# A change to a kernel

A Trainium2 kernel in raw Bass for eight cores. Each change is traced through the code before it is run; then its result is given, and at the end why.

## The inputs

From the reference program:

~~~python
D_MODEL = 1024
BATCH = 1
SEQ = 512
DEPTH = 1
DEC_BATCH = 1
DEC_SEQ = 32
PAST_LEN = 1024
CHUNK = 64
EPS = 1e-6
H_A = 8
Q_LORA = 384
KV_LORA = 256
NOPE = 64
ROPE = 32
V_A = 64
ROPE_THETA = 10000.0
Q_BLOCK = 128
MLA_SCALE = (NOPE + ROPE) ** -0.5
H_B = 8
DH_B = 64
BAND_PREV = 8
BAND = (BAND_PREV + 1) * CHUNK
WINDOW_B = BAND_PREV * CHUNK
REL_CLIP = 256
BAND_SCALE = DH_B ** -0.5
PEER_HEADS = 8
N_KEYS = 128
N_EXPERTS = N_KEYS * N_KEYS
D_KEY = 256
TOPK = 16
PEER_BLOCK = 128
PLE_DIM = 256
IN_SPLITS = (Q_LORA, KV_LORA, ROPE, H_B * DH_B, H_B * DH_B, H_B * DH_B, D_MODEL, D_MODEL)
IN_COLS = sum(IN_SPLITS)
kernel_name = "hybrid_mla_band_peer_stream_step"
_drawn_inputs = setup_inputs
def setup_inputs(seed: int = 0) -> dict:
    key = jax.random.key(seed)
    ks = iter(jax.random.split(key, 40))
    nrm = lambda shape, s=1.0: jax.random.normal(next(ks), shape, jnp.float32) * s
    gain = lambda shape: 1.0 + nrm(shape, 0.05)
    wb = min(WINDOW_B, PAST_LEN)
    return {
        "x_prompt": nrm((BATCH, SEQ, D_MODEL)),
        "x_sample": nrm((DEC_BATCH, DEC_SEQ, D_MODEL)),
        "cache_latent": nrm((DEPTH, DEC_BATCH, PAST_LEN, KV_LORA)),
        "cache_krope": nrm((DEPTH, DEC_BATCH, PAST_LEN, ROPE)),
        "cache_band_k": nrm((DEPTH, DEC_BATCH, wb, H_B, DH_B)),
        "cache_band_v": nrm((DEPTH, DEC_BATCH, wb, H_B, DH_B)),
        "p_prompt": nrm((DEPTH, BATCH, SEQ, PLE_DIM)),
        "p_sample": nrm((DEPTH, DEC_BATCH, DEC_SEQ, PLE_DIM)),
        "g_mix": gain((DEPTH, D_MODEL)),
        "w_in": nrm((DEPTH, D_MODEL, IN_COLS), D_MODEL ** -0.5),
        "g_q_lora": gain((DEPTH, Q_LORA)),
        "g_kv_lora": gain((DEPTH, KV_LORA)),
        "w_uq": nrm((DEPTH, Q_LORA, H_A * (NOPE + ROPE)), Q_LORA ** -0.5),
        "w_uk": nrm((DEPTH, KV_LORA, H_A, NOPE), KV_LORA ** -0.5),
        "w_uv": nrm((DEPTH, KV_LORA, H_A, V_A), KV_LORA ** -0.5),
        "rel_bias": nrm((DEPTH, H_B, 2 * REL_CLIP + 1), 0.1),
        "w_a_proj": nrm((DEPTH, H_A * V_A, D_MODEL), (H_A * V_A) ** -0.5),
        "w_b_proj": nrm((DEPTH, H_B * DH_B, D_MODEL), (H_B * DH_B) ** -0.5),
        "w_out": nrm((DEPTH, D_MODEL, D_MODEL), D_MODEL ** -0.5),
        "g_ffn": gain((DEPTH, D_MODEL)),
        "w_query": nrm((DEPTH, D_MODEL, PEER_HEADS * D_KEY), D_MODEL ** -0.5),
        "sub_keys": nrm((DEPTH, PEER_HEADS, 2, N_KEYS, D_KEY // 2), (D_KEY // 2) ** -0.5),
        "expert_u": nrm((DEPTH, N_EXPERTS, D_MODEL), D_MODEL ** -0.5),
        "expert_v": nrm((DEPTH, N_EXPERTS, D_MODEL), 0.5),
        "g_ple": gain((DEPTH, D_MODEL)),
        "w_ple_gate": nrm((DEPTH, D_MODEL, D_MODEL), D_MODEL ** -0.5),
        "w_ple_proj": nrm((DEPTH, PLE_DIM, D_MODEL), PLE_DIM ** -0.5),
        "g_final": gain((D_MODEL,)),
    }
def setup_inputs(seed=0):
    import zlib
    import numpy as np
    out = dict(_drawn_inputs(seed))
    spreads = {}
    factors = {'g_q_lora': 4.268, 'rel_bias': 3.13, 'g_ple': 6.317}
    for name, (base, spread) in spreads.items():
        noise = np.random.default_rng([zlib.crc32(name.encode()), seed]).standard_normal(out[name].shape)
        drawn = base * np.exp(spread * noise) if base else spread * noise
        out[name] = __import__('jax').numpy.asarray(drawn.astype(out[name].dtype))
    for name, factor in factors.items():
        out[name] = (out[name] * factor).astype(out[name].dtype)
    return out
~~~

## The kernel

This version passes the check below. Parts that the changes do not touch are left out, as marked.

~~~python
from contextlib import ExitStack
import numpy as np
import concourse.bass as bass
from concourse import mybir
F32 = mybir.dt.float32
F32R = mybir.dt.float32r
U32 = mybir.dt.uint32
ALU = mybir.AluOpType
ACT = mybir.ActivationFunctionType
AXX = mybir.AxisListType.X
AXXY = mybir.AxisListType.XY
CORES = 8
P = 128
D = 1024
KD = D // P
SEQ, SAMP, PAST = 512, 32, 1024
T = SEQ + SAMP
H2 = T // 2
CH = SEQ // CORES
OS = SAMP // CORES
R = CH + OS
OWN = SEQ - CH
QL, KVL, NOPE, ROPE = 384, 256, 64, 32
HEADS, PAIRS = 8, 4
NQ, NC = QL // P, KVL // P
LATW = KVL + 2 * ROPE
LATU = KVL + ROPE
LATQ = LATU // 4
MLA_SCALE = float(NOPE + ROPE) ** -0.5
BAND_SCALE = 0.125
# ... lines 31 to 37 stand in the diff
EPS = 1e-6
TT = 5
KB = PAST // P + 1
# ... lines 41 to 43 left out
SLOTS, SLOT = 5, 4096
C_IDENT, C_ONES, C_IOTA, C_PAIR, C_PAIRS, C_EPS, C_END = 0, 128, 256, 272, 400, 404, 405
G_MIX, G_Q, G_PLE, G_FFN, G_END = 0, 8, 11, 19, 27
PANELS = [("latent", 1), ("bk", 3), ("cq", 2), ("gate0", 4), ("up", 0), ("gate1", 1), ("bq", 2), ("gate2", 4), ("gate3", 1),
          ("bv", 0), ("mla_cache", 2), ("uv_bias", 4), ("band_cache", 3), ("a_proj", 1), ("b_proj", 0), ("out0", 2),
          ("out1", 4), ("query0", 1), ("query1", 3), ("query2", 0), ("query3", 2), ("ple0", 4)]
SLOT_OF = dict(PANELS)
# ... lines 51 to 57 left out
SAMPLE_UNIT = 3
# ... lines 59 to 66 left out
def schedule():
# ... lines 68 to 75 left out
    for u, first, end in ((1, 0, 8), (2, 9, 19), (3, 19, 30), (4, 31, 42)):
        for j in range(ROUTE_PARTS):
            beside[first + j * (end - first) // ROUTE_PARTS].append(("part", u, j))
    first = items.index((SAMPLE_UNIT + 1, 0))
# ... lines 80 to 92 left out
def accumulate(nc, out, pairs):
    n = len(pairs)
    for j, (lhs, rhs) in enumerate(pairs):
        last = nc.tensor.matmul(out, lhs, rhs, start=j == 0, stop=j == n - 1)
    return last
def layer(nc, d):
    with ExitStack() as outer:
        named = {}
        def S(name):
            if name not in named:
                named[name] = outer.enter_context(nc.semaphore(name))
            return named[name]
        def sb(c, name, shape, dtype=F32):
            return c.enter_context(nc.sbuf_tensor(name, shape, dtype))
        ps = outer.enter_context(nc.psum_tensor("banks", [P, 8, 512], F32))
        with ExitStack() as c:
            ring = sb(c, "ring", [P, SLOTS, SLOT])
        ring_low = sb(outer, "ring_low", [P, SLOTS, SLOT], F32R)
        const = sb(outer, "const", [P, C_END])
# ... lines 112 to 114 left out
        small = sb(outer, "small", [P, 72])
        spare = sb(outer, "spare", [1, 8])
        with ExitStack() as c:
# ... lines 118 to 129 left out
            prob = sb(c, "prob", [P, PAIRS, SEQ])
# ... lines 131 to 137 left out
            bandK = sb(c, "bandK", [P, PAIRS, T])
# ... lines 139 to 144 left out
            cTs = sb(c, "cTs", [P, NC, SAMP])
            kr4 = sb(c, "kr4", [P, TT, P])
            krT = sb(c, "krT", [P, SEQ])
            krS = sb(c, "krS", [P, MLAK])
            mask = sb(c, "mask", [P, SEQ])
            block_of = sb(c, "block_of", [P, PAIRS])
            qrP = sb(c, "qrP", [P, 2, CH])
            qrS = sb(c, "qrS", [P, SR])
            qlP = sb(c, "qlP", [P, NC, HEADS, CH])
            qlS = sb(c, "qlS", [P, NC, HEADS, OS])
            qbT = sb(c, "qbT", [P, PAIRS, CH])
# ... lines 156 to 163 stand in the diff
                oL = sb(late, "oL", [P, NC, HEADS, R])
            def in_place(tile, shape, letters):
                flat = tile.rearrange(f"p {letters} -> p ({letters})") if letters else tile
                return flat[:, 0:shape[0] * shape[1]].rearrange("p (c t) -> p c t", c=shape[0])
# ... lines 168 to 171 left out
        with ExitStack() as c:
# ... lines 173 to 189 left out
            total = sb(c, "total", [P, 2])
# ... lines 191 to 215 left out
        def slot_in(name):
            before = [n for n, s in PANELS[1:] if s == SLOT_OF[name]]
            return S(f"slot_in{SLOT_OF[name]}"), 16 * (before.index(name) + 1)
        def panel(name, k, n, first=0):
            return ring[:, SLOT_OF[name], first:first + k * n].rearrange("p (k n) -> p k n", k=k)
        latw = panel("latent", KD, LATU)
        x_in = [panel(name, 2, T, first) for name, first in X_SLOTS]
        uqn, uqr = panel("up", NQ, 512), panel("up", NQ, 512, 1536)
        ukT = panel("up", PAIRS, KVL, 3072)
# ... lines 225 to 231 stand in the diff
        items = [s[1:] for s in steps if s[0] == "pick"]
        sr = slice(CH, R)
# ... lines 234 to 242 left out
        def columns(bank, n, width=R):
# ... lines 244 to 246 left out
        def unit_rows(j):
            return P if j < PAIRS else SR
# ... lines 249 to 252 left out
        with nc.Block("layer") as block:
            @block.sync
            def _(sp):
                def load(tile, name, sem):
                    sp.dma_start(tile, d[name]).then_inc(S(sem), 16)
                def load_panel(name):
                    before = [n for n, s in PANELS if s == SLOT_OF[name]]
# ... lines 260 to 267 stand in the diff
                    sp.dma_start(x_in[i], d["xT"][:, 2 * i:2 * i + 2, :]).then_inc(S(f"x_in{i}"), 16)
                    cut = slice(2 * i, 2 * i + 2)
                    sp.dma_start(latw[:, cut, :], latent_rows[:, cut, 0:LATU]).then_inc(S(f"x_in{i}"), 16)
                load(const[:, :], "consts", "const_in")
# ... lines 272 to 276 left out
                sp.wait_ge(S("squared"), KD)
                sp.wait_ge(S("high_ready"), KD)
                sp.wait_ge(S("tail_ready"), KD)
                sp.wait_ge(S("low_ready"), KD)
                for name in ("up", "gate1", "bq"):
                    load_panel(name)
                load(krS[:, 0:PAST], "cache_krT", "tables_in")
                load(mask[:, :], "mask", "tables_in")
# ... lines 285 to 290 stand in the diff
                sp.wait_ge(S("krope_ready"), 1)
                sp.dma_start(d["o_krope"][0:CH, :], kr4[CH:P, 3, 0:ROPE]).then_inc(S("own_out"), 16)
                sp.dma_start(d["o_krope"][CH:R, :], kr4[0:OS, 4, 0:ROPE]).then_inc(S("own_out"), 16)
                sp.dma_start(d["o_kept"], d["band_kept"]).then_inc(S("results_out"), 16)
                for name in ("mla_cache", "uv_bias", "band_cache", "a_proj"):
                    load_panel(name)
                sp.wait_ge(S("bandK_in"), 2 * PAIRS)
                sp.dma_start(d["o_bk"], bandK[:, :, OWN:OWN + R]).then_inc(S("own_out"), 16)
                sp.wait_ge(S("bandV_in"), TT + 3)
                sp.dma_start(d["o_bv"][0:CH, :], bandV[CH:P, 3, :]).then_inc(S("own_out"), 16)
                sp.dma_start(d["o_bv"][CH:R, :], bandV[0:OS, 4, :]).then_inc(S("own_out"), 16)
# ... lines 302 to 307 left out
                sp.wait_ge(S("prob_turned"), 2 * PAIRS)
                sp.wait_ge(S("own_out"), 16 * 7)
# ... lines 310 to 315 left out
                sp.wait_ge(S("sample_y_ready"), 1)
                sp.dma_start(d["o_y"][sr, :], y_sample[sr, :]).then_inc(S("results_out"), 16)
                sp.wait_ge(S("y_ready"), 1)
                for n in range(2):
                    sp.dma_start(d["o_y"][0:CH, HALF * n:HALF * (n + 1)], y2[CH * n:CH * (n + 1), :]).then_inc(S("results_out"), 16)
                sp.wait_ge(S("results_out"), 64)
            @block.gpsimd
            def _(pool):
                nc.gpsimd.memset(lat[:, 4, :], 0.0).then_inc(S("pool_step"), 1)
                nc.gpsimd.memset(qbS[:, :], 0.0).then_inc(S("pool_step"), 1)
                pool.wait_ge(S("pool_step"), 2)
                nc.gpsimd.memset(block_of[:, :], 0.0).then_inc(S("pool_step"), 1)
                pool.wait_ge(S("pool_step"), 3)
# ... lines 329 to 334 stand in the diff
                    nc.gpsimd.tensor_scalar(h_tail[:, c, :], x_of(c)[:, OWN:T], gain[:, G_MIX + c:G_MIX + c + 1], None, ALU.mult
                                            ).then_inc(S("tail_ready"), 1)
                for n, name in ((2, "bk"), (4, "bv")):
# ... lines 338 to 340 left out
                    nc.gpsimd.tensor_tensor(low(name)[:, W_CUT:KD, :], panel(name, KD, 512)[:, W_CUT:KD, :],
                                            w_high[:, W_CUT:KD, :].bitcast(F32), ALU.subtract).then_inc(S("tail_ready"), 1)
                pool.wait_ge(S("tables_in"), 16 * 3)
                pool.wait_ge(S("bandV_out"), TT)
                nc.gpsimd.tensor_tensor(xgT[:, :, :], xT[:, :, :], gain[:, G_FFN:G_FFN + KD].unsqueeze(2).to_broadcast([P, KD, R]),
                                        ALU.mult).then_inc(S("pool_step"), 1)
                pool.wait_ge(S("hfT_in"), KD)
                pool.wait_ge(S("own_out"), 16 * 7)
                nc.gpsimd.memset(qTS[:, :, :], 0.0).then_inc(S("pool_step"), 1)
                nc.gpsimd.tensor_copy(spread[:, :, :].rearrange("p c (a t) -> p c a t", t=OS),
                                      hfT[:, :, CH:R].unsqueeze(2).to_broadcast([P, KD, SR, OS])).then_inc(S("pool_step"), 1)
# ... lines 352 to 360 left out
            def _(pe):
                def await_panel(name):
                    pe.wait_ge(*slot_in(name))
                def turned(out, tile, n):
                    return nc.tensor.transpose(out, tile, const[0:n, C_IDENT:C_IDENT + n])
# ... lines 366 to 508 left out
                turned(ps[:, 7, NC * SAMP:(NC + 1) * SAMP], kr4[0:SAMP, 4, :], SAMP).then_inc(S("c_turned"), 1)
# ... lines 510 to 521 left out
                for j in range(PAIRS):
                    two = slice(2 * j, 2 * j + 2)
                    for f in range(NC):
                        nc.tensor.matmul(ps[:, MLA_BANK[j], :], qlP[:, f, two, :].rearrange("p h t -> p (h t)"), cT[:, f, :],
                                         start=f == 0, stop=False)
                for j in range(PAIRS):
# ... lines 528 to 535 stand in the diff
                    last.then_inc(S("prob_turned"), 1)
# ... lines 537 to 555 stand in the diff
                    turn_prob(j, 5 + j % 2)
                pe.wait_ge(S("bandV_in"), TT + 3)
                for j in range(PAIRS):
                    if j == 2:
                        pe.wait_ge(S("mla_exp"), 5)
                    for hh in range(2):
# ... lines 562 to 577 stand in the diff
                    for a in range(4):
                        nc.tensor.matmul(ps[32 * a:32 * a + SR, 6, 0:KVL], probTS[:, 2 * a + k, :], mc[:, 2 * a + k, :],
                                         start=k == 0, stop=k == 1 and a > 0)
                nc.tensor.matmul(ps[0:SR, 6, 0:KVL], probTS[0:SAMP, KB - 1, :], lat[0:SAMP, 4, 0:KVL], start=False, stop=True
                                 ).then_inc(S("sample_mixed"), 1)
                prompt_mix(1)
                pe.wait_ge(S("oS_in"), 1)
                for f in range(NC):
# ... lines 586 to 600 stand in the diff
                    last = accumulate(nc, ps[r, 5, (hd // 2) * R:(hd // 2 + 1) * R],
                                      [(uv[:, f, hd * 64:(hd + 1) * 64], oL[:, f, hd, :]) for f in range(NC)])
                last.then_inc(S("oA_out"), 1)
                for j in range(2, PAIRS):
# ... lines 605 to 615 stand in the diff
                    r = slice(64 * (hd % 2), 64 * (hd % 2) + 64)
                    last = accumulate(nc, ps[r, 7, (hd // 2) * CH:(hd // 2 + 1) * CH],
# ... lines 618 to 623 stand in the diff
                                 ).then_inc(S("sample_mixed"), 1)
                await_panel("a_proj")
# ... lines 626 to 631 stand in the diff
                        for p in range(PAIRS):
                            last = turned(ps[:, 5, p * P:(p + 1) * P], oS[:, p * P:(p + 1) * P], P)
                        last.then_inc(S("oS_turned"), 1)
                await_panel("b_proj")
# ... lines 636 to 643 left out
                await_panel("out0")
                await_panel("out1")
# ... lines 646 to 655 left out
                def rows_in(sample):
                    if not sample:
                        pe.wait_ge(S("x_ready"), 4)
                    for c in range(KD // 2):
                        for n in range(2):
# ... lines 661 to 663 left out
                                out, rows = ps[64 * n:64 * n + 64, 0, c * P:(c + 1) * P], xT[:, 4 * n + c, 0:CH]
                            nc.tensor.matmul(out, rows, const[:, C_IDENT:C_IDENT + P], start=c == 0, stop=False)
# ... lines 666 to 672 stand in the diff
                            last = nc.tensor.matmul(out, spread[:, c, :], ident, start=True, stop=True)
                        else:
# ... lines 675 to 687 left out
                def query_of(j):
                    await_panel(f"query{j}")
# ... lines 690 to 810 left out
            def _(act):
                def copy(out, src, sem, scale=1.0):
                    nc.scalar.activation(out, src, ACT.Copy, scale=scale).then_inc(S(sem), 1)
                count = [0]
                def done(ins):
                    count[0] += 1
                    ins.then_inc(S("scalar_step"), 1)
                def after():
                    act.wait_ge(S("scalar_step"), count[0])
# ... lines 820 to 850 left out
                for t in range(TT):
# ... lines 852 to 855 left out
                    else:
                        for a in range(4):
                            r = slice(32 * a, 32 * a + SAMP)
                            part = nc.scalar.activation(lat[0:SAMP, t, LATQ * a:LATQ * (a + 1)], ps[r, 2 + t, 0:LATQ], ACT.Copy,
                                                        scale=rcol[r, t:t + 1])
# ... lines 861 to 879 left out
                for i in (0, 2):
                    act.wait_ge(S("qlat_out"), i + 1)
                    for tile, cols, sem in ((qlP, slice(0, CH), "qlP_in"), (qlS, slice(CH, R), "qlS_in")):
# ... lines 883 to 892 left out
                act.wait_ge(*slot_in("bv"))
                act.wait_ge(S("bandK_out"), 2 * PAIRS)
                for cut in (slice(0, W_CUT), slice(W_CUT, KD)):
                    nc.scalar.activation(w_high[:, cut, :], panel("bv", KD, 512)[:, cut, :], ACT.Copy).then_inc(S("high_ready"), 1)
# ... lines 897 to 904 left out
                for a in range(4):
                    copy(bandV[0:SAMP, TT - 1, a * P:(a + 1) * P], quarter[32 * a:32 * a + SAMP, :], "bandV_in")
                for j in range(PAIRS):
# ... lines 908 to 929 stand in the diff
                    act.wait_ge(S("o_out"), f + 1)
                    copy(oL[:, f, :, 0:CH], ps[:, 4 + f, :].rearrange("p (h t) -> p h t", h=HEADS), "oL_in")
# ... lines 932 to 934 left out
                copy(probT[:, :, 0:P], ps[:, 2, :].rearrange("p (b r) -> p b r", b=4), "probT_even_in")
                act.wait_ge(S("oA_out"), 1)
# ... lines 937 to 942 stand in the diff
                def sample_step(j):
                    if j in (1, 7):
# ... lines 945 to 948 left out
                        nc.scalar.activation(small[sr, roots:roots + 1], small[sr, sums:sums + 1], ACT.Sqrt,
                                             bias=const[sr, C_EPS:C_EPS + 1], scale=1.0 / D).then_inc(S("sample_rooted"), 1)
                    if j == 5:
                        act.wait_ge(S("sample_inverted"), 4)
                        act.wait_ge(S("sample_gate_out"), 1)
                        for a in range(4):
                            r = slice(32 * a, 32 * a + OS)
                            nc.scalar.activation(gate_sample[sr, 2 * P * a:2 * P * (a + 1)], ps[r, 4, 0:2 * P], ACT.Sigmoid,
                                                 scale=small[r, 45:46]).then_inc(S("sample_gate_in"), 1)
# ... lines 958 to 961 left out
                for step in steps:
                    j = step[1]
                    if step[0] == "query_copy":
# ... lines 965 to 971 stand in the diff
                        n = routed_rows(j)
                        act.wait_ge(S("route_scored"), j + 1)
# ... lines 974 to 1025 left out
            def _(dve):
                tensor_tensor, tensor_scalar, tensor_copy = nc.vector.tensor_tensor, nc.vector.tensor_scalar, nc.vector.tensor_copy
                count = [0]
                def done(ins):
                    count[0] += 1
                    ins.then_inc(S("vector_step"), 1)
                def after():
                    dve.wait_ge(S("vector_step"), count[0])
# ... lines 1034 to 1105 left out
                tensor_tensor(qrP[:, :, :], turned_q[:, 0, :, 0:CH], turned_q[:, 1, :, 0:CH], ALU.add).then_inc(S("qrope_ready"), 1)
                done(tensor_tensor(turned_q[:, 0, :, CH:R], turned_q[:, 0, :, CH:R], turned_q[:, 1, :, CH:R], ALU.add))
                after()
                dve.wait_ge(S("pool_step"), 7)
# ... lines 1110 to 1114 left out
                for i in (1, 3):
                    dve.wait_ge(S("qlat_out"), i + 1)
                    for tile, cols, sem in ((qlP, slice(0, CH), "qlP_in"), (qlS, slice(CH, R), "qlS_in")):
# ... lines 1118 to 1121 left out
                dve.wait_ge(S("pool_step"), 2)
# ... lines 1123 to 1129 left out
                dve.wait_ge(S("tables_in"), 16 * 3)
                tensor_copy(cTs[:, :, :], columns(7, NC, SAMP)).then_inc(S("cTs_in"), 1)
# ... lines 1132 to 1189 stand in the diff
                for f in range(NC):
# ... lines 1191 to 1209 stand in the diff
                dve.wait_ge(S("oS_turned"), 2)
                for hh in range(2):
                    r = slice(64 * hh, 64 * hh + 64)
                    step = P + 2 * OS
                    own_heads = ps[r, 5:7, :].rearrange("p b c -> p (b c)")[:, 0:PAIRS * step].rearrange("p (q x) -> p q x", x=step)
                    nc.vector.tensor_reduce(oBT[r, :, CH:R], own_heads[:, :, OS * hh:OS * hh + P].rearrange(
                        "p q (a x) -> p q x a", x=SR)[:, :, 0:OS, :], AXX, ALU.add).then_inc(S("oBS_in"), 1)
                dve.wait_ge(S("a_out"), 2)
                done(tensor_tensor(gateT[:, 0, 4:KD, :], gateT[:, 0, 4:KD, :], columns(1, 4), ALU.mult))
                for n, (first, end) in enumerate(((0, 4), (4, 6), (6, KD))):
                    rows = slice(first, end)
                    dve.wait_ge(S("b_out"), n + 1)
# ... lines 1222 to 1228 stand in the diff
                        nc.vector.scalar_tensor_tensor(hfT[:, m, :], ps[:, *OUT_AT[m]], gain[:, G_FFN + m:G_FFN + m + 1],
                                                       xgT[:, m, :], ALU.mult, ALU.add).then_inc(S("hfT_in"), 1)
                for n, (first, end) in enumerate(((0, 4), (4, 6), (6, 7), (7, KD))):
# ... lines 1232 to 1408 left out
def kernel(**inputs):
# ... lines 1410 to 1432 left out
    every["mla_cache"] = np.concatenate([tiled(np.ascontiguousarray(lat.T)), tiled(lat)], 1)
# ... lines 1434 to 1451 left out
    const = np.zeros((P, C_END), np.float32)
# ... lines 1453 to 1473 left out
    for core in range(CORES):
# ... lines 1475 to 1485 left out
        turned = np.zeros((TT * P, 2 * ROPE), np.float32)
# ... lines 1487 to 1491 left out
        m["mask"] = np.tile(np.where(later, np.float32(NEG), np.float32(0.0)), (P, 1))
        bias = rel[:, np.clip(own[:, None] - prompt[None], -clip, clip) + clip]
        bias[:, :, later] = NEG
        bias = bias.reshape(PAIRS, 2, CH, SEQ).transpose(1, 2, 0, 3).reshape(P, -1)
        keyS = np.concatenate([PAST - WIN + np.arange(WIN), positions[order[SEQ:]]])
        biasS = np.zeros((P, BANDK), np.float32)
        biasS[:SR] = rel[:, np.clip(positions[ownS][:, None] - keyS[None], -clip, clip) + clip].reshape(SR, BANDK)
        m["uv_bias"] = np.concatenate([tiled(v["w_uv"][0].reshape(KVL, HEADS * 64)), bias, biasS], 1)
# ... lines 1500 to 1521 left out
~~~

## The check

Each version is built for the chip and then run in the instruction-level simulator with its race detector on. The run must end, and the outputs must be finite and agree with the reference within bounds. A version can fail by a data race, a semaphore race, a deadlock, NaN or inf, wrong values, a read of memory that it has not written, or a refusal by the build. The simulator fills memory that was never written with NaN and refuses most reads of bytes that still belong to an earlier tile.

## Change 1, to the kernel above

~~~diff
--- before.py
+++ after.py
@@ -31,7 +31,7 @@
 WIN = 512
 BANDK = WIN + SAMP
 MLAK = PAST + SAMP
-MLA3 = MLAK // 3
+MLAR, BANDR = PAST // 4, WIN // 4
 SR = HEADS * OS
 NEG = -1e30
 REMOVED = -3e38
@@ -156,8 +156,13 @@
             qbS = sb(c, "qbS", [P, PAIRS * 40])
             h_tail = sb(c, "h_tail", [P, KD, T - OWN])
             gateT = sb(c, "gateT", [P, 2, KD, R])
+            same_row = sb(c, "same_row", [P, P])
+            merge = sb(c, "merge", [P, 2, 8])
+            peaks = sb(c, "peaks", [1, 5, SR])
+            removed = sb(c, "removed", [1, SAMP])
+            biasS = sb(c, "biasS", [P, BANDR + SAMP])
+            probS = sb(c, "probS", [P, MLAR + SAMP])
             with ExitStack() as late:
-                probS = sb(late, "probS", [SR, MLAK])
                 probT = sb(late, "probT", [P, 4, SEQ])
                 probTS = sb(late, "probTS", [P, KB, SR])
                 oS = sb(late, "oS", [P, 512])
@@ -225,7 +230,6 @@
         mcT, mc = panel("mla_cache", NC, PAST), panel("mla_cache", PAST // P, KVL, 2048)
         uv = panel("uv_bias", NC, 512)
         bias = panel("uv_bias", PAIRS, SEQ, 1024)
-        biasS = panel("uv_bias", 1, BANDK, 3072)
         bcK, bcV = panel("band_cache", PAIRS, WIN), panel("band_cache", 4, 512, 2048)
         ple_gate = [panel("ple0", KD, HALF), ple1]
         steps = schedule()
@@ -260,8 +264,8 @@
                     if name != before[0]:
                         for sem, value in USED[before[before.index(name) - 1]]:
                             sp.wait_ge(S(sem), value)
-                    width = d[name].shape[1]
-                    sp.dma_start(ring[:, SLOT_OF[name], 0:width], d[name]).then_inc(slot_in(name)[0], 16)
+                    width = 3072 if name == "uv_bias" else d[name].shape[1]
+                    sp.dma_start(ring[:, SLOT_OF[name], 0:width], d[name][:, 0:width]).then_inc(slot_in(name)[0], 16)
                 load(gain[:, :], "gains", "gain_in")
                 latent_rows = d["latent"].rearrange("p (c n) -> p c n", c=KD)
                 for i in range(4):
@@ -285,6 +289,11 @@
                 sp.dma_start(xT[:, :, :], d["xT"][:, :, OWN:OWN + R]).then_inc(S("tables_in"), 16)
                 for name in ("gate2", "gate3", "bv"):
                     load_panel(name)
+                sp.wait_ge(S("pool_step"), 9)
+                for a in range(4):
+                    first = 3072 + BANDR * a
+                    sp.dma_start(biasS[SR * a:SR * (a + 1), 0:BANDR], d["uv_bias"][0:SR, first:first + BANDR]).then_inc(S("bias_in"), 16)
+                sp.dma_start(biasS[0:SR, BANDR:BANDR + SAMP], d["uv_bias"][0:SR, 3072 + WIN:3072 + BANDK]).then_inc(S("bias_in"), 16)
                 sp.wait_ge(S("latent_ready"), TT)
                 sp.dma_start(d["o_latent"][0:CH, :], lat[CH:P, 3, 0:KVL]).then_inc(S("own_out"), 16)
                 sp.dma_start(d["o_latent"][CH:R, :], lat[0:OS, 4, 0:KVL]).then_inc(S("own_out"), 16)
@@ -329,6 +338,10 @@
                 for j in range(PAIRS):
                     nc.gpsimd.memset(block_of[ROPE * j:ROPE * (j + 1), j:j + 1], 1.0).then_inc(S("pool_step"), 1)
                 pool.wait_ge(S("pool_step"), 7)
+                nc.gpsimd.memset(removed[:, :], NEG).then_inc(S("pool_step"), 1)
+                pool.wait_ge(S("pool_step"), 8)
+                nc.gpsimd.memset(biasS[:, :], 0.0).then_inc(S("pool_step"), 1)
+                pool.wait_ge(S("pool_step"), 9)
                 pool.wait_ge(S("gain_in"), 16)
                 for c in range(KD):
                     pool.wait_ge(S(f"x_in{c // 2}"), 32)
@@ -528,8 +541,40 @@
                     r = slice(ROPE * j, ROPE * (j + 1))
                     nc.tensor.matmul(ps[:, MLA_BANK[j], :], qrP[r, :, :].rearrange("p h t -> p (h t)"), krT[r, :],
                                      start=False, stop=True).then_inc(S("scored"), 1)
+                await_panel("mla_cache")
+                pe.wait_ge(S("tables_in"), 16 * 3)
+                pe.wait_ge(S("gate_in"), 3)
+                for s, (q, keys_of) in enumerate([(qlS[:, f].rearrange("p h t -> p (h t)"), mcT[:, f, :]) for f in range(NC)]
+                                                 + [(qrS[:, :], krS[:, 0:PAST])]):
+                    for a in range(4):
+                        nc.tensor.matmul(ps[32 * a:32 * a + SR, 3, 0:MLAR], q, keys_of[:, MLAR * a:MLAR * (a + 1)],
+                                         start=s == 0, stop=s == NC)
+                accumulate(nc, ps[0:SR, 3, MLAR:MLAR + SAMP], [(qlS[:, f].rearrange("p h t -> p (h t)"), cTs[:, f, :]) for f in range(NC)]
+                           + [(qrS[:, :], krS[:, PAST:MLAK])])
+                def no_new_keys(bank, first):
+                    for a in range(1, 4):
+                        last = nc.tensor.matmul(ps[32 * a:32 * a + SR, bank, first:first + SAMP], const[0:1, C_ONES:C_ONES + SR],
+                                                removed[:, :], start=True, stop=True)
+                    return last
+                no_new_keys(3, MLAR).then_inc(S("scored"), 1)
+                def join_step(n, step, bank):
+                    if step == 0:
+                        pe.wait_ge(S("sample_peaked"), n + 1)
+                        last = nc.tensor.matmul(ps[0:1, bank, 0:P], merge[:, n, 0:1], const[:, C_IDENT:C_IDENT + P], start=True, stop=True)
+                    elif step == 1:
+                        pe.wait_ge(S("peak_joined"), n + 1)
+                        last = nc.tensor.matmul(ps[:, bank, P:P + 1], peaks[:, 1:5, :].rearrange("o a r -> o (a r)"),
+                                                const[0:1, C_ONES:C_ONES + 1], start=True, stop=True)
+                    else:
+                        pe.wait_ge(S("share_ready"), n + 1)
+                        last = nc.tensor.matmul(ps[:, bank, P + 1:P + 2], same_row[:, :], merge[:, n, 5:6], start=True, stop=True)
+                    last.then_inc(S("join_out"), 1)
                 for t in range(TT - 1):
                     band_values(t)
+                    if t == 0:
+                        pe.wait_ge(S("gate_in"), 4)
+                    if t < 3:
+                        join_step(0, t, 4)
                 def turn_prob(j, bank):
                     for b in range(4):
                         last = turned(ps[:, bank, b * P:(b + 1) * P], prob[:, j, b * P:(b + 1) * P], P)
@@ -537,19 +582,13 @@
                 for j in range(2):
                     pe.wait_ge(S("mla_ready"), j + 1)
                     turn_prob(j, 5 + j)
-                await_panel("mla_cache")
-                pe.wait_ge(S("tables_in"), 16 * 3)
-                pe.wait_ge(S("mla_peaked"), 4)
-                pe.wait_ge(S("gate_in"), 4)
-                for j in range(3):
-                    for k0, k1 in ((j * MLA3, min((j + 1) * MLA3, PAST)), (PAST, MLAK)):
-                        if k0 == PAST and j < 2:
-                            continue
-                        keys_of = [mcT[:, f, k0:k1] if k0 < PAST else cTs[:, f, :] for f in range(NC)]
-                        last = accumulate(nc, ps[0:SR, 2 + j, k0 - j * MLA3:k1 - j * MLA3],
-                                          [(qlS[:, f].rearrange("p h t -> p (h t)"), keys_of[f]) for f in range(NC)]
-                                          + [(qrS[:, :], krS[:, k0:k1])])
-                last.then_inc(S("scored"), 1)
+                def turn_sample(bank, blocks, width, count):
+                    pe.wait_ge(S(count), 5)
+                    for b in range(blocks):
+                        turned(ps[:, bank, b * P:(b + 1) * P], probS[:, b * P:(b + 1) * P], P)
+                    turned(ps[0:SAMP, bank, width:width + SR], probS[0:SR, width:width + SAMP], SR).then_inc(S("probS_turned"), 1)
+                pe.wait_ge(S("mla_peaked"), 3)
+                turn_sample(7, 2, MLAR, "mla_exp")
                 for j in range(2, PAIRS):
                     pe.wait_ge(S("mla_ready"), j + 1)
                     pe.wait_ge(S(("probT_even_in", "probT_odd_in")[j % 2]), 1)
@@ -562,16 +601,12 @@
                         r = slice(64 * hh, 64 * hh + 64)
                         last = nc.tensor.matmul(ps[r, j, :], qbT[r, j, :], bandK[r, j, 0:SEQ], start=True, stop=True)
                     last.then_inc(S("band_scored"), 1)
-                pe.wait_ge(S("mla_ready"), 5)
-                for b in range(KB):
-                    n = min(P, MLAK - b * P)
-                    last = turned(ps[0:n, 7, b * SR:(b + 1) * SR], probS[:, b * P:b * P + n], SR)
-                last.then_inc(S("probS_turned"), 1)
                 def prompt_mix(f):
                     accumulate(nc, ps[:, 4 + f, :], [(lat[:, b, f * P:(f + 1) * P], probT[:, b, :]) for b in range(4)]
                                ).then_inc(S("o_out"), 1)
                 pe.wait_ge(S("probT_even_in"), 2)
                 pe.wait_ge(S("probT_odd_in"), 2)
+                pe.wait_ge(S("sample_weighed"), 1)
                 prompt_mix(0)
                 pe.wait_ge(S("probTS_in"), 1)
                 for k in range(2):
@@ -586,15 +621,19 @@
                     last = turned(ps[:, 6, f * P:(f + 1) * P], oS[:, f * P:(f + 1) * P], P)
                 last.then_inc(S("oS_turned"), 1)
                 await_panel("band_cache")
-                accumulate(nc, ps[0:SR, 7, :], [(qbS[:, SR * p:SR * (p + 1)], bcK[:, p, :]) for p in range(PAIRS)])
-                pe.wait_ge(S("oLS_in"), 1)
-                accumulate(nc, ps[0:SR, 6, KVL:KVL + SAMP], [(qbS[:, SR * p:SR * (p + 1)], bandK[:, p, SEQ:T]) for p in range(PAIRS)]
-                           ).then_inc(S("band_scored"), 1)
+                for p in range(PAIRS):
+                    for a in range(4):
+                        nc.tensor.matmul(ps[32 * a:32 * a + SR, 7, 0:BANDR], qbS[:, SR * p:SR * (p + 1)],
+                                         bcK[:, p, BANDR * a:BANDR * (a + 1)], start=p == 0, stop=p == PAIRS - 1)
+                accumulate(nc, ps[0:SR, 7, BANDR:BANDR + SAMP], [(qbS[:, SR * p:SR * (p + 1)], bandK[:, p, SEQ:T]) for p in range(PAIRS)])
+                no_new_keys(7, BANDR).then_inc(S("band_scored"), 1)
                 for j in range(2):
                     pe.wait_ge(S("band_ready"), j + 1)
                     pe.wait_ge(S("biased"), 3 + j)
                     turn_prob(j, 2 + j)
+                join_step(1, 0, 1)
                 await_panel("uv_bias")
+                pe.wait_ge(S("oLS_in"), 1)
                 pe.wait_ge(S("oL_in"), 2)
                 for hd in range(HEADS):
                     r = slice(64 * (hd % 2), 64 * (hd % 2) + 64)
@@ -605,11 +644,9 @@
                     pe.wait_ge(S("band_ready"), j + 1)
                     pe.wait_ge(S(("probT_even_in", "probT_odd_in")[j % 2]), 3)
                     turn_prob(j, 2 + j % 2)
-                pe.wait_ge(S("band_ready"), 5)
-                for b in range(5):
-                    n = min(P, BANDK - b * P)
-                    last = turned(ps[0:n, 6, b * SR:(b + 1) * SR], probS[:, b * P:b * P + n], SR)
-                last.then_inc(S("probS_turned"), 1)
+                join_step(1, 1, 1)
+                pe.wait_ge(S("oLS_in"), 1)
+                turn_sample(6, 1, BANDR, "band_exp")
                 pe.wait_ge(S("probT_even_in"), 4)
                 pe.wait_ge(S("probT_odd_in"), 4)
                 for hd in range(HEADS):
@@ -618,6 +655,7 @@
                                       [(bandV[:, b, hd * 64:(hd + 1) * 64], probT[:, b, hd * CH:(hd + 1) * CH]) for b in range(4)])
                 last.then_inc(S("oB_out"), 1)
                 pe.wait_ge(S("probTS_in"), 2)
+                join_step(1, 2, 1)
                 for a in range(4):
                     nc.tensor.matmul(ps[32 * a:32 * a + SR, 4, :], probTS[:, a, :], bcV[:, a, :], start=True, stop=a > 0)
                 nc.tensor.matmul(ps[0:SR, 4, :], probTS[0:SAMP, 4, :], bandV[0:SAMP, 4, :], start=False, stop=True
@@ -626,6 +664,8 @@
                 pe.wait_ge(S("oAT_in"), 1)
                 w = panel("a_proj", PAIRS, D)
                 for n in range(2):
+                    if n == 1:
+                        pe.wait_ge(S("sample_weighed"), 2)
                     columns_out(n, w, oAT, 4, 512 * n).then_inc(S("a_out"), 1)
                     if n == 0:
                         pe.wait_ge(S("oS_in"), 2)
@@ -666,7 +706,7 @@
                 def repeat(s):
                     if s:
                         pe.wait_ge(S("rep_in"), 1)
-                        pe.wait_ge(S("pool_step"), 10)
+                        pe.wait_ge(S("pool_step"), 12)
                     for c in range(KD):
                         out, ident = ps[:, 4 + c // 4, (c % 4) * P:(c % 4 + 1) * P], const[:, C_IDENT:C_IDENT + P]
                         if s:
@@ -908,22 +948,26 @@
                     act.wait_ge(S("mla_peaked"), j + 1)
                     nc.scalar.activation(prob[:, j, :], prob[:, j, :], ACT.Exp, bias=small[:, 24 + j:25 + j], scale=MLA_SCALE,
                                          accum_out=small[:, 32 + j:33 + j]).then_inc(S("mla_exp"), 1)
+                act.wait_ge(S("sample_peaked"), 1)
+                nc.scalar.activation(probS[:, :], ps[:, 3, 0:MLAR + SAMP], ACT.Exp, bias=merge[:, 0, 1:2], scale=MLA_SCALE,
+                                     accum_out=merge[:, 0, 2:3]).then_inc(S("mla_exp"), 1)
+                def range_weight(n, scale):
+                    act.wait_ge(S("peak_apart"), n + 1)
+                    nc.scalar.activation(merge[:, n, 4:5], merge[:, n, 3:4], ACT.Exp, scale=scale).then_inc(S("range_weight"), 1)
                 for t in range(TT - 1):
                     values_in(t)
+                    if t == 1:
+                        range_weight(0, MLA_SCALE)
                 def even_in(j):
                     act.wait_ge(S("prob_turned"), j + 1)
                     copy(probT[:, :, j * P:(j + 1) * P], ps[:, 5, :].rearrange("p (b r) -> p b r", b=4), "probT_even_in")
                 even_in(0)
-                act.wait_ge(S("mla_peaked"), 5)
-                nc.scalar.activation(probS[:, :].rearrange("p (a b) -> p a b", a=3), ps[0:SR, 2:5, 0:MLA3], ACT.Exp,
-                                     bias=small[0:SR, 28:29], scale=MLA_SCALE, accum_out=small[0:SR, 36:37]
-                                     ).then_inc(S("mla_exp"), 1)
                 even_in(2)
                 def band_softmax(j):
-                    act.wait_ge(S("band_peaked"), j + 1)
-                    tile, n = (prob[:, j, :], P) if j < PAIRS else (probS[:, 0:BANDK], SR)
-                    nc.scalar.activation(tile, tile, ACT.Exp, bias=small[0:n, 24 + j:25 + j],
-                                         accum_out=small[0:n, 32 + j:33 + j]).then_inc(S("band_exp"), 1)
+                    act.wait_ge(*((S("band_peaked"), j + 1) if j < PAIRS else (S("sample_peaked"), 2)))
+                    tile, shift, total = ((prob[:, j, :], small[:, 24 + j:25 + j], small[:, 32 + j:33 + j]) if j < PAIRS else
+                                          (probS[:, 0:BANDR + SAMP], merge[:, 1, 0:1], merge[:, 1, 2:3]))
+                    nc.scalar.activation(tile, tile, ACT.Exp, bias=shift, accum_out=total).then_inc(S("band_exp"), 1)
                 for j in range(2):
                     band_softmax(j)
                 for f in range(NC):
@@ -937,6 +981,7 @@
                 copy(oAT[:, :, :], columns(5, PAIRS), "oAT_in")
                 act.wait_ge(S("prob_turned"), PAIRS + 3)
                 copy(probT[:, :, 2 * P:3 * P], ps[:, 2, :].rearrange("p (b r) -> p b r", b=4), "probT_even_in")
+                range_weight(1, 1.0)
                 act.wait_ge(S("oB_out"), 1)
                 copy(oBT[:, :, 0:CH], columns(7, PAIRS, CH), "oB_in")
                 fetch_table(ACT.Sqrt, 0)
@@ -965,7 +1010,7 @@
                         act.wait_ge(S("query_out"), j + 1)
                         by_head = ps[:, 2 + j % 2, 0:4 * R].rearrange("p (h s t) -> p h s t", h=2, s=2)
                         copy(qT[:, j, :, :].rearrange("p s (h t) -> p h s t", h=2), by_head[:, :, :, 0:CH], "qT_in")
-                        act.wait_ge(S("pool_step"), 9)
+                        act.wait_ge(S("pool_step"), 11)
                         copy(qTS[:, :, 72 * j:72 * j + 72].rearrange("p s (h x) -> p h s x", x=36)[:, :, :, 0:OS],
                              by_head[:, :, :, CH:R], "qTS_in")
                     elif step[0] == "score_copy":
@@ -1132,58 +1177,76 @@
                 tensor_copy(krS[:, PAST:MLAK], ps[:, 7, NC * SAMP:(NC + 1) * SAMP]).then_inc(S("cTs_in"), 1)
                 band_key(7)
                 values_low("bv", 3)
+                dve.wait_ge(S("const_in"), 16)
+                done(nc.vector.tensor_reduce(same_row[:, 0:SR], const[:, C_IDENT:C_IDENT + P].rearrange("p (a r) -> p r a", a=4),
+                                             AXX, ALU.add))
+                after()
+                done(tensor_copy(same_row[:, SR:P].rearrange("p (a r) -> p a r", a=3),
+                                 same_row[:, 0:SR].unsqueeze(1).to_broadcast([P, 3, SR])))
                 def latent_peak(j):
                     dve.wait_ge(S("scored"), j + 1)
-                    n = unit_rows(j)
-                    if j < PAIRS:
-                        done(tensor_tensor(prob[:, j, :], ps[:, (5, 6, 7, 2)[j], :], mask[:, :], ALU.add))
-                        after()
-                    src, axes = (prob[:, j, :], AXX) if j < PAIRS else (ps[0:SR, 2:5, 0:MLA3], AXXY)
-                    done(nc.vector.tensor_reduce(small[0:n, 48 + j:49 + j], src, axes, ALU.max, negate=True))
-                    after()
-                    tensor_scalar(small[0:n, 24 + j:25 + j], small[0:n, 48 + j:49 + j], MLA_SCALE, None, ALU.mult
+                    done(tensor_tensor(prob[:, j, :], ps[:, (5, 6, 7, 2)[j], :], mask[:, :], ALU.add))
+                    after()
+                    done(nc.vector.tensor_reduce(small[:, 48 + j:49 + j], prob[:, j, :], AXX, ALU.max, negate=True))
+                    after()
+                    tensor_scalar(small[:, 24 + j:25 + j], small[:, 48 + j:49 + j], MLA_SCALE, None, ALU.mult
                                   ).then_inc(S("mla_peaked"), 1)
                 def scale(j, tile, prefix):
                     dve.wait_ge(S(f"{prefix}_exp"), j + 1)
-                    n = unit_rows(j)
-                    done(nc.vector.reciprocal(small[0:n, 54 + j:55 + j], small[0:n, 32 + j:33 + j]))
-                    after()
-                    tensor_scalar(tile, tile, small[0:n, 54 + j:55 + j], None, ALU.mult).then_inc(S(f"{prefix}_ready"), 1)
+                    done(nc.vector.reciprocal(small[:, 54 + j:55 + j], small[:, 32 + j:33 + j]))
+                    after()
+                    tensor_scalar(tile, tile, small[:, 54 + j:55 + j], None, ALU.mult).then_inc(S(f"{prefix}_ready"), 1)
+                def join_peaks(n, bank):
+                    dve.wait_ge(S("join_out"), 3 * n + 1)
+                    done(nc.vector.tensor_reduce(peaks[:, 0, :], ps[0:1, bank, 0:P].rearrange("o (a r) -> o r a", a=4), AXX, ALU.min))
+                    after()
+                    tensor_copy(peaks[:, 1:5, :], peaks[:, 0:1, :].to_broadcast([1, 4, SR])).then_inc(S("peak_joined"), 1)
+                def peaks_apart(n, bank):
+                    dve.wait_ge(S("join_out"), 3 * n + 2)
+                    tensor_tensor(merge[:, n, 3:4], ps[:, bank, P:P + 1], merge[:, n, 0:1], ALU.subtract).then_inc(S("peak_apart"), 1)
+                def share(n):
+                    dve.wait_ge(S("range_weight"), n + 1)
+                    tensor_tensor(merge[:, n, 5:6], merge[:, n, 4:5], merge[:, n, 2:3], ALU.mult).then_inc(S("share_ready"), 1)
+                def weigh_ranges(n, bank):
+                    dve.wait_ge(S("join_out"), 3 * n + 3)
+                    done(nc.vector.reciprocal(merge[:, n, 6:7], ps[:, bank, P + 1:P + 2]))
+                    after()
+                    tensor_tensor(merge[:, n, 7:8], merge[:, n, 4:5], merge[:, n, 6:7], ALU.mult).then_inc(S("sample_weighed"), 1)
                 for j in range(PAIRS):
                     latent_peak(j)
+                dve.wait_ge(S("scored"), 5)
+                done(nc.vector.tensor_reduce(merge[:, 0, 0:1], ps[:, 3, 0:MLAR + SAMP], AXX, ALU.max, negate=True))
+                after()
+                tensor_scalar(merge[:, 0, 1:2], merge[:, 0, 0:1], MLA_SCALE, None, ALU.mult).then_inc(S("sample_peaked"), 1)
                 for j in range(PAIRS):
                     scale(j, prob[:, j, :], "mla")
+                join_peaks(0, 4)
+                peaks_apart(0, 4)
+                share(0)
+                weigh_ranges(0, 4)
                 def odd_in(j):
                     dve.wait_ge(S("prob_turned"), j + 1)
                     tensor_copy(probT[:, :, j * P:(j + 1) * P], ps[:, 6, :].rearrange("p (b r) -> p b r", b=4)
                                 ).then_inc(S("probT_odd_in"), 1)
                 odd_in(1)
-                latent_peak(PAIRS)
+                dve.wait_ge(S("probS_turned"), 1)
+                tensor_copy(probTS[:, 0:KB - 1, :].rearrange("p (a k) r -> p k a r", k=2),
+                            ps[:, 7, 0:2 * P].rearrange("p (k a r) -> p k a r", k=2, a=4))
+                tensor_copy(probTS[0:SAMP, KB - 1, :], ps[0:SAMP, 7, MLAR:MLAR + SR]).then_inc(S("probTS_in"), 1)
                 odd_in(3)
-                scale(PAIRS, probS[:, :], "mla")
                 dve.wait_ge(*slot_in("uv_bias"))
                 def band_peak(j):
                     dve.wait_ge(S("band_scored"), j + 1)
-                    n = unit_rows(j)
-                    if j < PAIRS:
-                        tile = prob[:, j, :]
-                        tensor_tensor(tile, ps[:, j, :], bias[:, j, :], ALU.add).then_inc(S("biased"), 1)
-                    else:
-                        tile = probS[:, 0:BANDK]
-                        tensor_tensor(probS[:, 0:WIN], ps[0:SR, 7, :], biasS[0:SR, 0, 0:WIN], ALU.add)
-                        tensor_tensor(probS[:, WIN:BANDK], ps[0:SR, 6, KVL:KVL + SAMP], biasS[0:SR, 0, WIN:BANDK], ALU.add
-                                      ).then_inc(S("biased"), 1)
+                    tensor_tensor(prob[:, j, :], ps[:, j, :], bias[:, j, :], ALU.add).then_inc(S("biased"), 1)
                     dve.wait_ge(S("biased"), j + 1)
-                    nc.vector.tensor_reduce(small[0:n, 24 + j:25 + j], tile, AXX, ALU.max, negate=True).then_inc(S("band_peaked"), 1)
+                    nc.vector.tensor_reduce(small[:, 24 + j:25 + j], prob[:, j, :], AXX, ALU.max, negate=True
+                                            ).then_inc(S("band_peaked"), 1)
                 for j in range(2):
                     band_peak(j)
-                dve.wait_ge(S("probS_turned"), 1)
-                tensor_copy(probTS[:, 0:KB - 1, :], ps[:, 7, 0:(KB - 1) * SR].rearrange("p (b r) -> p b r", r=SR))
-                tensor_copy(probTS[0:SAMP, KB - 1, :], ps[0:SAMP, 7, (KB - 1) * SR:KB * SR]).then_inc(S("probTS_in"), 1)
                 for j in range(2, PAIRS):
                     band_peak(j)
                 dve.wait_ge(S("sample_mixed"), 1)
-                tensor_copy(oS[:, 0:KVL], ps[:, 6, 0:KVL]).then_inc(S("oS_in"), 1)
+                tensor_scalar(oS[:, 0:KVL], ps[:, 6, 0:KVL], merge[:, 0, 7:8], None, ALU.mult).then_inc(S("oS_in"), 1)
                 for j in range(2):
                     scale(j, prob[:, j, :], "band")
                 dve.wait_ge(S("oS_turned"), 1)
@@ -1191,19 +1254,30 @@
                     last = nc.vector.tensor_reduce(oL[:, f, :, CH:R], ps[:, 6, f * P:(f + 1) * P].rearrange(
                         "p (a h t) -> p h t a", a=4, t=OS), AXX, ALU.add)
                 last.then_inc(S("oLS_in"), 1)
+                dve.wait_ge(S("band_scored"), PAIRS + 1)
+                dve.wait_ge(S("bias_in"), 16 * 5)
+                tensor_tensor(probS[:, 0:BANDR + SAMP], ps[:, 7, 0:BANDR + SAMP], biasS[:, :], ALU.add).then_inc(S("biased"), 1)
+                dve.wait_ge(S("biased"), PAIRS + 1)
+                done(nc.vector.tensor_reduce(merge[:, 1, 0:1], probS[:, 0:BANDR + SAMP], AXX, ALU.max, negate=True))
+                after()
+                tensor_copy(merge[:, 1, 1:2], merge[:, 1, 0:1]).then_inc(S("sample_peaked"), 1)
                 for j in range(2, PAIRS):
                     scale(j, prob[:, j, :], "band")
-                band_peak(PAIRS)
-                scale(PAIRS, probS[:, 0:BANDK], "band")
-                for j in range(1, PAIRS, 2):
+                join_peaks(1, 1)
+                def band_odd_in(j):
                     dve.wait_ge(S("prob_turned"), PAIRS + j + 1)
                     tensor_copy(probT[:, :, j * P:(j + 1) * P], ps[:, 3, :].rearrange("p (b r) -> p b r", b=4)
                                 ).then_inc(S("probT_odd_in"), 1)
+                band_odd_in(1)
+                band_odd_in(3)
+                peaks_apart(1, 1)
                 dve.wait_ge(S("probS_turned"), 2)
-                tensor_copy(probTS[:, 0:4, :], ps[:, 6, 0:4 * SR].rearrange("p (b r) -> p b r", r=SR))
-                tensor_copy(probTS[0:SAMP, 4, :], ps[0:SAMP, 6, 4 * SR:5 * SR]).then_inc(S("probTS_in"), 1)
+                tensor_copy(probTS[:, 0:4, :], ps[:, 6, 0:P].rearrange("p (b r) -> p b r", r=SR))
+                tensor_copy(probTS[0:SAMP, 4, :], ps[0:SAMP, 6, BANDR:BANDR + SR]).then_inc(S("probTS_in"), 1)
+                share(1)
+                weigh_ranges(1, 1)
                 dve.wait_ge(S("sample_mixed"), 2)
-                tensor_copy(oS[:, :], ps[:, 4, :]).then_inc(S("oS_in"), 1)
+                tensor_scalar(oS[:, :], ps[:, 4, :], merge[:, 1, 7:8], None, ALU.mult).then_inc(S("oS_in"), 1)
                 dve.wait_ge(S("gate_in"), 4)
                 dve.wait_ge(S("a_out"), 1)
                 done(tensor_tensor(gateT[:, 0, 0:4, :], gateT[:, 0, 0:4, :], columns(0, 4), ALU.mult))
@@ -1222,7 +1296,7 @@
                     done(tensor_tensor(gateT[:, 1, rows, :], gateT[:, 1, rows, :], columns((2, 3, 4)[n], end - first), ALU.mult))
                     after()
                     tensor_tensor(mergedT[:, rows, :], gateT[:, 0, rows, :], gateT[:, 1, rows, :], ALU.add).then_inc(S("merged"), 1)
-                dve.wait_ge(S("pool_step"), 8)
+                dve.wait_ge(S("pool_step"), 10)
                 for n, (first, end) in enumerate(((0, 4), (4, 6), (6, 7), (7, KD))):
                     dve.wait_ge(S("out_out"), n + 1)
                     for m in range(first, end):
~~~

### Trace

1. The diff in order.
- Constants: MLAR = 256, BANDR = 128; MLA3 removed.
- SBUF: same_row, merge, peaks, removed, biasS [P,160] and probS [P,288] join scope c; probS leaves `late`.
- SP: uv_bias loads 3072 columns; five DMAs fill biasS (bias_in) after pool_step 9.
- Pool: memsets of removed and biasS; later pool_step waits rise by 2.
- PE: sample MLA scores in bank 3, join steps in banks 4 and 1, `turn_sample` in banks 7 and 6, band scores in bank 7.
- ACT: sample exp from PSUM, range_weight.
- DVE: same_row, joins, weighed oS.

2. Space. The additions in c are 512+64+640+128+640+1152 = 3136 bytes per partition. probS [SR,1056] gave back 4224 in `late`.

3. Pool counts. Steps 1 to 3, then four block_of memsets give 7, removed 8, biasS 9, xgT 10, qTS 11, spread 12. The changed waits name 10, 11 and 12, and DVE's waits for 7 and 2 still mean the same writes. The printed counts agree.

4. biasS. The memset finishes at 9 and SP waits 9 before the DMAs, so both writers are ordered. Each a fills rows 32a..32a+31 from columns 3072+128a; the last copies 3584..3615. The source has 1024+2048+544 = 3616 columns, so it stays in bounds. DVE waits `bias_in` 80, the full five. Rows 32..127, columns 128..159, keep 0.0.

5. Does PE read `removed` before Pool wrote it? PE has no pool_step wait in the new block. It does `await_panel("mla_cache")`, and SP issues that load after `sp.wait_ge(S("pool_step"), 9)`. That chain orders the write first.

6. Bank 3 scores. SR = 32, so range a fills quadrant a, columns 0..255. At s=0 each a starts its own quadrant; s=1 and s=2 accumulate. The group at 256..287 then starts in quadrant 0 and clears bits, but the first group is complete there and its data stay. As the Trainium skill's PSUM page states, `first_mm` clears bits, not data, over the bank and written quadrants. `no_new_keys` fills quadrants 1..3. All 128×288 values are written; K = 1 operands both start at partition 0.

7. Removed waits. The old block waited mla_peaked 4 and gate_in 4; now gate_in 3 stands before bank 3. Mla_peaked 4 protected bank 2, which the new scores do not write. It also covered, by DVE order, cTs, krS's tail, qrS and DVE's part of qlS. Those have their own semaphores (`cTs_in`, `qlS_in`), and bank 7 held the cTs source before score j=2 overwrites it. The PE lines that would wait, and which gate sits in bank 3, are left out; no printed line shows a gap.

8. Softmax over ranges. merge0 = −max of each row; merge1 is that times the scale. Step 0 turns the column into a row in `ps[0:1, bank, 0:P]`; DVE takes the min over a, which is −global max, and copies it four times. Step 1 brings back a column at P. Subtraction gives max_a − gmax ≤ 0, so weights are at most 1. same_row[p,q] is 1 when p and q agree modulo 32, hence the sum over four ranges. At least one range has weight about 1 and sum at least 1, so the reciprocal is finite. Masked columns give exp of about −1e29, zero. A rounding of gmax cancels between weight and total.

9. Join handshake 0, bank 4. PE: sample_peaked 1 → join_out 1; DVE → peak_joined 1; PE → join_out 2; DVE → peak_apart 1; ACT, after values_in(1), → range_weight 1; DVE → share_ready 1; PE → join_out 3; DVE → sample_weighed 1. PE interleaves band_values 0, 1, 2, and ACT's values_in(0) and (1) need only bandV_out from those trips. No cycle. prompt_mix(0) into bank 4 waits sample_weighed 1, after the reciprocal.

10. share(0) reads merge2 from ACT's fifth exp while DVE waits only range_weight 1. ACT issued that later, and the skill's PSUM page calls ScalarE's queue strict FIFO. Queue order alone is not a statement of completion, but range_weight(0) waits peak_apart 1, with values_in(0) and (1), which wait on PE, also between it and the exp. The edge is narrow in form only.

11. turn_sample(7). It waits mla_exp 5 and mla_peaked 3 (bank 7 is score j=2, drained). Block b of range a is key block 2a+b; the copy `(a k) r -> p k a r` puts it at probTS[2a+k], which is what the mix reads. New keys land at 256..287 on 32 partitions and go to block 8. Bank 7 is rewritten only after PE's probTS_in 1.

12. Banks 2 and 3 reused by band_scored j=2,3: `pe.wait_ge(S("mla_exp"), 5)` stands at j == 2 and covers the sample exp's read of bank 3 and DVE's read of bank 2.

13. Band half. Bank 7 in four quadrants, p=0 starts, p=3 ends; then 128..159. DVE waits band_scored 5, then adds over 160 columns; probS's old content was turned (probS_turned 1). Join 1 uses bank 1, whose score read is covered by `biased` ≥ 3. DVE order: sample_peaked 2, scale 2 and 3, join_peaks (join_out 4), odd 1, odd 3, peaks_apart (5), probTS, share, weigh (6). PE order: turn 0,1, step 0, oA, turn 2,3, step 1, turn_sample, oB, step 2. Each wait is fed by an earlier item.

14. turn_sample(6) waits oLS_in 1 for DVE's bank 6 read and band_exp 5 for the data. ACT's range_weight(1) follows the copy waiting prob_turned 7, which PE reaches first. Bank 4's mix follows oL_in 2, and columns_out n=1 waits sample_weighed 2 before bank 1.

15. Counts that shrank: mla_ready, band_ready, mla_peaked and band_peaked now stop at 4. The printed waits ask at most 4. The USED table is left out, so a wait for 5 there cannot be excluded.

16. Operands: the DVE operations take at most one PSUM tensor each, and merge, ps and peaks start at partition 0. The exp writes SBUF from PSUM with [P,1] bias. All legal.

17. Weighing. No printed line yields a fault. The riskiest new accesses are the early bank 3 scores, closed by gate_in 3 and the hidden input waits, and the read of `removed`, closed by SP's wait for pool_step 9. The remaining risk lies in the left-out bank assignments and USED. The forecast is a pass.

Verdict before the run: it passes the check (chance of passing: 73 in 100).

### Result

The version failed with a data race.

~~~text
RaceCondition: Single-core race (core 0)
READ(merge) without proper synchronization with prior op WRITE(merge) which is DVE instruction #128, but this READ is only synchronized with DVE instructions through #127.
Prior Instruction I-3346 : DVE TensorTensor wait:S[vector_step]>=32 out=[dt.float32@merge_set+15:[[16, 128], [1, 1]]] in=[dt.float32@merge_set+12:[[16, 128], [1, 1]], dt.float32@merge_set+14:[[16, 128], [1, 1]]] op=AluOpType.mult  update:S[sample_weighed]++1
Current Instruction I-3348 : DVE TensorScalarPtr wait:S[sample_mixed]>=2 out=[dt.float32@oS_set:[[512, 128], [1, 512]]] in=[dt.float32@banks_set+2048:[[4096, 128], [1, 512]], dt.float32@merge_set+15:[[16, 128], [1, 1]]] op0=AluOpType.mult reverse0=False op1=AluOpType.bypass reverse1=False apply_transpose=False is_tensor_scalar_addr=False is_scalar_tensor_tensor=False is_tensor_tensor_scan=False negate_second_output=False  update:S[oS_in]++1
~~~

## Trying a fix

The earlier access is DVE #128, the last multiply of `weigh_ranges(1, 1)`: it writes `merge[:, 1, 7:8]` (merge_set+15) and raises `sample_weighed` to 2. The read is the `tensor_scalar` into `oS` that takes this column as its pointer scalar. It waits only for `sample_mixed` 2, and PE's second mix waits for `probTS_in` 2 and issues `join_step(1, 2, 1)`, never for `sample_weighed` 2; PE waits for that only later, before `columns_out` n = 1. Queue order on DVE does not make the write visible. Change 1 set it off by turning the plain `oS` copy into a weighed one. A repair must order the read after the multiply. The first weighing needs nothing: `prompt_mix(0)` follows `sample_weighed` 1 and precedes `sample_mixed` 1. A wait on DVE is the direct edge and leaves PE's mix free.

~~~diff
--- before.py
+++ after.py
@@ -1277,4 +1277,5 @@
                 share(1)
                 weigh_ranges(1, 1)
+                dve.wait_ge(S("sample_weighed"), 2)
                 dve.wait_ge(S("sample_mixed"), 2)
                 tensor_scalar(oS[:, :], ps[:, 4, :], merge[:, 1, 7:8], None, ALU.mult).then_inc(S("oS_in"), 1)
~~~

`sample_weighed` gains one from each `weigh_ranges`, so 2 means that the multiply into `merge[:, 1, 7:8]` has completed. That multiply stands before the new wait in DVE's own stream and depends on nothing after it, so no cycle arises, and no count or space total changes. The other printed `merge` reads have `after()` or a chain through PE or ACT. What remains is a fault hidden behind this one, likely in left-out lines such as USED or tiles of the next scope. Chance of passing: 83 in 100.

The patched version passed the check.

The run confirms the cause and the patch, though the patched version was not run on a chip. It cures the fault: the wait asks for the writer's own second increment. It gives up no part of the change. The forecast's `after()` or chain for the other `merge` reads rests at one place on queue order: for `share(0)` the printed lines show only ScalarE's order between the sample exp and `range_weight(0)`.

## Why change 1 failed

The deciding rule is that a VectorE instruction which reads what an earlier one wrote needs, between the two, a wait that proves the write complete or an explicit drain. The message applies it, and the Trainium skill on VectorE agrees: queue order and the DRAIN do not make a same-engine read-after-write safe.

Before the change these lines were safe because the sample probabilities were scaled before they were turned, PE waited for `band_ready` 5, and `oS` was a plain copy of PSUM with no scalar from VectorE.

On a chip the hazard is of a real kind: the skill reports stale reads of a [P,1] statistic used as the next operation's scalar. Here the wait for five mix matmuls stands between and would probably hide it, but nothing guarantees that (not run).

The trace in hindsight. Step 13 stopped too early. It ended the DVE list at "weigh (6)" and closed with "Each wait is fed by an earlier item", which answers deadlock only. The consumer `tensor_scalar(oS[:, :], ps[:, 4, :], merge[:, 1, 7:8], ...)` was never visited. The question to ask was what its wait proves about the weight.

Step 16 tested the operands' legality but not their visibility. Step 17's "No printed line yields a fault" was therefore false. Step 10 offered a wait on `peak_apart` and `values_in` as support, yet no printed line shows that either proves that the sample exp completed; only ScalarE's queue order is shown there, and the patched version keeps those lines.

To carry over. When a VectorE instruction reads what an earlier VectorE instruction wrote, a [P,1] scalar included, follow the waits before the reader back to an increment that the writer raised or that comes after the writer's completion, separately for each half. A wait on another engine's increment counts only if that engine, directly or through a chain of waits, waited for such an increment before raising its own.
